# A change to a kernel

A Trainium2 kernel in raw Bass for eight cores. Each change is traced through the code before it is run; then its result is given, and at the end why.

## The inputs

From the reference program:

~~~python
D_MODEL = 2048
BATCH = 4
SEQ = 2048
DEPTH = 1
DEC_BATCH = 32
DEC_SEQ = 16
PAST_LEN = 4096
CHUNK = 64
Q_BLOCK = 128
EPS = 1e-6
MLA_HEADS = 8
Q_LORA = 512
KV_LORA = 512
NOPE_DIM = 128
ROPE_DIM = 64
V_DIM = 128
ROPE_THETA = 10000.0
MLA_SCALE = (NOPE_DIM + ROPE_DIM) ** -0.5
GLA_HEADS = 4
GLA_DK = 128
GLA_DV = 256
GATE_RANK = 16
GATE_TAU = 16.0
MLA_WIDTH = MLA_HEADS * V_DIM
GLA_WIDTH = GLA_HEADS * GLA_DV
MIX_WIDTH = MLA_WIDTH + GLA_WIDTH
IN_SPLITS = (Q_LORA, KV_LORA, ROPE_DIM, GLA_HEADS * GLA_DK, GLA_HEADS * GLA_DK, GLA_WIDTH, GATE_RANK, GLA_WIDTH)
D_IN = Q_LORA + KV_LORA + ROPE_DIM + 2 * GLA_HEADS * GLA_DK + GLA_WIDTH + GATE_RANK + GLA_WIDTH
D_FF = -(-8 * D_MODEL // (3 * 256)) * 256
PLE_DIM = 256
def setup_inputs(seed: int = 0) -> dict:
    key = jax.random.key(seed)
    ks = jax.random.split(key, 32)
    def nrm(k, shape, scale):
        return jax.random.normal(k, shape, jnp.float32) * scale
    def gain(k, n):
        return 1.0 + 0.05 * jax.random.normal(k, (DEPTH, n), jnp.float32)
    return {
        "x_prompt": nrm(ks[0], (BATCH, SEQ, D_MODEL), 1.0),
        "x_sample": nrm(ks[1], (DEC_BATCH, DEC_SEQ, D_MODEL), 1.0),
        "cache_ckv": nrm(ks[2], (DEPTH, DEC_BATCH, PAST_LEN, KV_LORA), 1.0),
        "cache_krope": nrm(ks[3], (DEPTH, DEC_BATCH, PAST_LEN, ROPE_DIM), 1.0),
        "state_gla": nrm(ks[4], (DEPTH, DEC_BATCH, GLA_HEADS, GLA_DK, GLA_DV), 2.0),
        "p_prompt": nrm(ks[5], (DEPTH, BATCH, SEQ, PLE_DIM), 1.0),
        "p_sample": nrm(ks[6], (DEPTH, DEC_BATCH, DEC_SEQ, PLE_DIM), 1.0),
        "g_pre_mix": gain(ks[7], D_MODEL),
        "w_in": nrm(ks[8], (DEPTH, D_MODEL, D_IN), D_MODEL ** -0.5),
        "g_q": gain(ks[9], Q_LORA),
        "w_uq": nrm(ks[10], (DEPTH, Q_LORA, MLA_HEADS * (NOPE_DIM + ROPE_DIM)), Q_LORA ** -0.5),
        "w_uk": nrm(ks[11], (DEPTH, KV_LORA, MLA_HEADS, NOPE_DIM), KV_LORA ** -0.5),
        "g_kv": gain(ks[12], KV_LORA),
        "w_ga": nrm(ks[13], (DEPTH, GATE_RANK, GLA_HEADS * GLA_DK), GATE_RANK ** -0.5),
        "b_ga": nrm(ks[14], (DEPTH, GLA_HEADS * GLA_DK), 0.1),
        "w_uv": nrm(ks[15], (DEPTH, KV_LORA, MLA_HEADS, V_DIM), KV_LORA ** -0.5),
        "g_gla": gain(ks[16], GLA_DV),
        "w_out": nrm(ks[17], (DEPTH, MIX_WIDTH, D_MODEL), MIX_WIDTH ** -0.5),
        "g_post_mix": gain(ks[18], D_MODEL),
        "g_pre_ffn": gain(ks[19], D_MODEL),
        "w_gate": nrm(ks[20], (DEPTH, D_MODEL, D_FF), D_MODEL ** -0.5),
        "w_up": nrm(ks[21], (DEPTH, D_MODEL, D_FF), D_MODEL ** -0.5),
        "w_down": nrm(ks[22], (DEPTH, D_FF, D_MODEL), D_FF ** -0.5),
        "g_post_ffn": gain(ks[23], D_MODEL),
        "w_ple": nrm(ks[24], (DEPTH, PLE_DIM, D_MODEL), PLE_DIM ** -0.5),
        "w_ple_gate": nrm(ks[25], (DEPTH, D_MODEL, D_MODEL), D_MODEL ** -0.5),
    }
~~~

## The kernel

This version passes the check below. Parts that the changes do not touch are left out, as marked.

~~~python
import numpy as np
import concourse.bass as bass
import concourse.mybir as mybir
from concourse.bass_utils import run_bass_kernel_spmd
from contextlib import ExitStack
F32 = mybir.dt.float32
BF16 = mybir.dt.bfloat16
AF = mybir.ActivationFunctionType
ALU = mybir.AluOpType
D = 2048
NOWN = 1088
NNAT = 2112
# ... lines 13 to 17 left out
LINE = 64
class Arena:
# ... lines 20 to 23 left out
    def at(self, off, shape, dt):
        es = 2 if dt == BF16 else 4
        n = int(np.prod(shape))
        nb = (n * es + LINE - 1) // LINE * LINE
        assert off % LINE == 0 and off + nb <= self.nbytes, (off, nb)
        ap = self.t[:, off // 4:(off + nb) // 4]
# ... lines 30 to 36 left out
        self.end = off + nb
# ... lines 38 to 44 left out
class ConstPack:
# ... lines 46 to 49 left out
    def add(self, name, arr):
# ... lines 51 to 54 left out
        self.cols.append(a)
        self.n += arr.shape[1]
    def pack(self):
        return np.ascontiguousarray(np.concatenate(self.cols, axis=1))
# ... lines 59 to 63 left out
def build_consts(p):
# ... lines 65 to 70 left out
    cb.add("ident", np.eye(128))
# ... lines 72 to 75 left out
    cb.add("ind3", np.concatenate([u >= 0, u < 64, u >= 64], axis=1) / 16)
# ... lines 77 to 85 left out
    ropek = np.concatenate([c, c, -s, s], axis=1).reshape(17, 128, 128).transpose(1, 0, 2).reshape(128, 17 * 128)
# ... lines 87 to 89 left out
    ropeq[0:64, 0:NOWN] = np.concatenate([c, c], axis=1).T
    ropeq[0:64, NOWN:] = np.concatenate([-s, s], axis=1).T
    return cf, cb, np.ascontiguousarray(ropek), ropeq
def build_program(cf_off, cf_n, cb_off, cb_n):
# ... lines 94 to 134 left out
    with ExitStack() as st:
        sem = lambda name: st.enter_context(nc.semaphore(name))
        sems = lambda name, n: [sem(f"{name}{i}") for i in range(n)]
        A = Arena(nc, st, 207 * 1024)
        bank_t = [st.enter_context(nc.psum_tensor(f"ps{i}", [128, 512], F32)) for i in range(8)]
        PS = [b[:, :] for b in bank_t]
        PSB = [b[:, :].bitcast(BF16) for b in bank_t]
# ... lines 142 to 146 left out
        D_RING = D_X + 95744
# ... lines 148 to 153 left out
        ckvT = A.alloc((4, NNAT), BF16)
        kgT = A.alloc((NNAT,), BF16)
# ... lines 156 to 165 left out
        ident = lambda T: cbv("ident", T, 0, T)
# ... lines 167 to 180 left out
        a_self, d_self = sem("act_step"), sem("dve_step")
# ... lines 182 to 188 left out
        def dve_step(inst):
            n_self["dve"] += 1
            inst.then_inc(d_self, 1)
            return n_self["dve"]
# ... lines 193 to 259 left out
        def keys_transposed(e, G):
# ... lines 261 to 264 left out
            for j in range(ns):
                i = e.transpose(out=PSB[7][0:80, j * 128:j * 128 + T], in_=kgb_r[G % 2][0:T, j, :], identity=ident(T))
# ... lines 267 to 326 left out
        def pa_act(e):
# ... lines 328 to 339 left out
            for G, (s0, ns, T) in enumerate(GRP):
# ... lines 341 to 347 left out
                if G < 4:
                    k = act_step(e.copy(out=lnv[:, 2 * G * 128:(2 * G + 2) * 128].rearrange("p (a t) -> p a t", t=128),
                               in_=rb.rearrange("p (a two t) -> p a two t", two=2, t=128)[:, :, 1, :]))
                else:
                    k = act_step(e.copy(out=lnv[:, 1024:1088], in_=rb))
                e.wait_ge(a_self, k)
                e.activation(out=rb, in_=rb, func=AF.Exp, scale=-0.5).then_inc(s_rb, 1)
# ... lines 355 to 364 left out
                e.activation(out=fnc[:, 0:w], in_=fnc[:, 0:w], func=AF.Exp, scale=-0.5).then_inc(s_fn, 1)
                for m in range(4):
                    e.wait_ge(s_cfd, 4 * G + m + 1)
                    e.copy(out=ckvT[:, m, s0 * 128:s0 * 128 + w], in_=cf_r[G % 2][m][:, 0:w]).then_inc(s_cb2, 1)
        def pa_dve(e):
            def gains(G, lo, hi):
                for s in range(GRP[G][0] + lo, GRP[G][0] + hi):
# ... lines 372 to 378 left out
            e.memset(kgT[64:96, :], 1.0).then_inc(s_init, 1)
# ... lines 380 to 382 left out
            for G, (s0, ns, T) in enumerate(GRP):
# ... lines 384 to 391 left out
                k = dve_step(e.tensor_copy(out=fnc[:, 0:w], in_=PS[5][:, 0:w]))
# ... lines 393 to 406 left out
                k = dve_step(e.tensor_copy(out=rcol[0:T, s0:s0 + ns], in_=PS[6][0:T, 400:400 + ns]))
# ... lines 408 to 413 left out
                for j in range(ns):
# ... lines 415 to 421 left out
                    k = dve_step(e.scalar_tensor_tensor(out=rts[0:T, j, 32:64], in0=P[:, 0:32], scalar=r, in1=tab[:, 96:128],
# ... lines 423 to 425 left out
                k = dve_step(e.tensor_tensor(out=krf[0:T, 0:ns, :], in0=rtc[0:T, 0:ns, :], in1=rts[0:T, 0:ns, :], op=ALU.add))
# ... lines 427 to 429 left out
                e.tensor_copy(out=kgT[0:80, s0 * 128:s0 * 128 + w], in_=PSB[7][0:80, 0:w]).then_inc(s_kgT, 1)
# ... lines 431 to 455 left out
        for s in range(17):
# ... lines 457 to 459 left out
            if own(s):
                PR.append(("q", s))
# ... lines 462 to 506 left out
        def g_pe(e):
# ... lines 508 to 514 left out
            def gate(s):
# ... lines 516 to 519 left out
                e.matmul(PS[3][0:T, :], lhsT=kgT[64:81, s * 128:s * 128 + T], rhs=WGA[64:81, :], start=True, stop=True,
# ... lines 521 to 542 left out
            def turn_qk(s):
# ... lines 544 to 548 left out
                for x, part in enumerate((kt_r[s % 2], qt)):
                    for h in range(4):
                        c = (x * 4 + h) * T
                        i = e.transpose(out=PSB[5][:, c:c + T], in_=part[0:T, h * 128:(h + 1) * 128], identity=ident(T))
# ... lines 553 to 594 left out
            def update(s, lo=0, hi=None):
# ... lines 596 to 598 left out
                for i_ in range(lo, n_up(s) if hi is None else hi):
                    ring_wait(e, ("u", s, i_))
                    for h in (2 * (i_ % 2), 2 * (i_ % 2) + 1):
                        l = kt_r[s % 2][0:T, h * 128:(h + 1) * 128] if s < 16 else khm[0:T, i_ // 2, h * 128:(h + 1) * 128]
                        i = e.matmul(pbank(("u", s, i_))[:, h % 2 * 256:(h % 2 + 1) * 256], lhsT=l,
# ... lines 604 to 661 left out
        def g_act(e):
            def gate(s):
# ... lines 664 to 669 left out
                k = act_step(e.activation(out=ab[0:T, :], in_=ab[0:T, :], func=AF.Exp, scale=-1.0))
                e.wait_ge(a_self, k)
                e.activation(out=ab[0:T, :], in_=ab[0:T, :], func=AF.Ln, bias=1.0).then_inc(s_ln, 1)
            def decay(s):
# ... lines 674 to 677 left out
                i = e.activation(out=E2[0:T, :], in_=d, func=AF.Exp, scale=1.0 if s % 2 == 0 and s < 16 else -1.0)
                if own(s):
                    if s > 1:
                        e.wait_ge(s_qt, n_own(s) - 1)
                    i = e.activation(out=E1[0:T, :], in_=d, func=AF.Exp)
                if s == 16:
                    i = e.activation(out=E3[0:T, :], in_=PS[6][0:T, :], func=AF.Exp)
# ... lines 685 to 690 left out
                e.activation(out=eb_r[s % 2][:, 0:12 if s < 16 else 16], in_=PS[3][:, 0:12 if s < 16 else 16],
                             func=AF.Exp).then_inc(s_eb, 1)
# ... lines 693 to 697 left out
            def turned(s):
# ... lines 699 to 702 left out
                e.copy(out=kq[:, 0:w], in_=PSB[5][:, 0:w]).then_inc(s_kq, 1)
# ... lines 704 to 719 left out
            def out_rms(s):
# ... lines 721 to 724 left out
                e.activation(out=rso[:, 0:w], in_=rso[:, 0:w], func=AF.Exp, scale=-0.5).then_inc(s_rso, 1)
# ... lines 726 to 755 left out
        def g_dve(e):
            def gate(s):
# ... lines 758 to 761 left out
                k = dve_step(e.scalar_tensor_tensor(out=la[0:T, :], in0=PS[3][0:T, :], scalar=0.0, in1=ab[0:T, :], op0=ALU.min,
                                                    op1=ALU.subtract))
                e.wait_ge(d_self, k)
                k = dve_step(e.tensor_copy(out=lah[0:T, :], in_=la[0:T, :]))
                e.wait_ge(d_self, k)
                e.tensor_tensor(out=lal[0:T, :], in0=la[0:T, :], in1=lah[0:T, :], op=ALU.subtract).then_inc(s_la, 1)
            def k_decay(s):
# ... lines 769 to 777 left out
                k = dve_step(e.tensor_scalar(out=rcm[0:T, :], in0=cfv("rowm_s", T), scalar1=rcol[0:T, s:s + 1], scalar2=None,
# ... lines 779 to 806 left out
            def state_add(s, lo=0, hi=None):
                e.wait_ge(s_eb, s + 1)
                for i_ in range(lo, n_up(s) if hi is None else hi):
                    key = ("u", s, i_)
                    e.wait_ge(s_p, p_at[key] + 1)
                    if i_ == 0 and s >= 1:
                        e.wait_ge(s_S, n_S(s - 1, 1))
                    if s < 16 and i_ == 0:
# ... lines 815 to 818 left out
                    if s == 16 and i_ % 2 == 0:
                        e.wait_ge(s_sm[i_ // 2], 16)
                    for h in (2 * (i_ % 2), 2 * (i_ % 2) + 1):
                        if s < 16:
                            S_f, c = Sst, 3 * h + (1 if own(s) else 0)
                        else:
                            S_f, c = Ssm[i_ // 2], 4 * h + i_ // 2
# ... lines 826 to 872 left out
        q_nopeT = A.at(wk_at, (8, NOWN), BF16)
        q_ropeT = A.at(wk_at + 17408, (8, NOWN), BF16)
# ... lines 875 to 916 left out
        def own_latents(e, lo, hi):
            for v in range(lo, hi):
# ... lines 919 to 934 left out
        def own_squares(e, lo, hi):
            for v in range(lo, hi):
# ... lines 937 to 939 left out
                if m == 0:
# ... lines 941 to 943 left out
                    e.activation(out=vv[:, 0:N], in_=lnv[:, t0:t0 + N], func=AF.Exp).then_inc(s_rsq, 1)
                e.activation(out=sqb[:, m, 0:N], in_=pbank(("c", v))[:, 0:N], func=AF.Square).then_inc(s_bf, 1)
        def own_rms(e, gi):
# ... lines 947 to 950 left out
            e.activation(out=fq[:, 0:N], in_=fq[:, 0:N], func=AF.Exp, scale=-0.5).then_inc(s_cqr, 1)
        def own_copies(e, lo, hi):
            for v in range(lo, hi):
# ... lines 954 to 1008 left out
        def q_act(e):
            e.wait_ge(s_rsq, 3)
            e.activation(out=rsq, in_=lnv, func=AF.Exp, scale=-0.5).then_inc(s_rsq, 1)
# ... lines 1012 to 1017 left out
            for n in range(24):
                t0, N = OG[n // 8]
                e.wait_ge(s_p, p_at[("n", n)] + 1)
                e.copy(out=q_nopeT[:, n % 8, t0:t0 + N], in_=pbank(("n", n))[:, 0:N]).then_inc(s_bf, 1)
        def q_dve(e):
            def r_scale(v):
                t0, N = OG[v % 3]
                e.wait_ge(s_p, p_at[("r", v)] + 1)
                if v >= 2:
                    e.wait_ge(s_silr, v - 1)
                e.tensor_tensor(out=tr_r[v % 2][:, 0:N], in0=pbank(("r", v))[:, 0:N], in1=rsq[:, t0:t0 + N],
                                op=ALU.mult).then_inc(s_tr2, 1)
            own_var(e, 2)
            own_normed(e, 2)
            e.wait_ge(s_rsq, 4)
            e.wait_ge(s_mx, 9)
            r_scale(0)
            for v in range(24):
                f, (t0, N) = v // 3, OG[v % 3]
                if v < 23:
                    r_scale(v + 1)
                e.wait_ge(s_silr, v + 1)
                m = mixT[:, 8 + f, t0:t0 + N]
                e.scalar_tensor_tensor(out=m, in0=sgb_r[v % 2][:, 0:N], scalar=GV[:, 36 + f % 2:37 + f % 2], in1=m,
                                       op0=ALU.mult, op1=ALU.mult).then_inc(s_rg, 1)
            e.wait_ge(s_rope, 32)
            e.wait_ge(s_cqn, 3)
            for n in range(24):
                gi, h = n // 8, n % 8
                t0, N = OG[gi]
                e.wait_ge(s_px, n + 1)
                px, pxr = PS[4 + n % 2 * 2][0:64, 0:N], PS[5 + n % 2 * 2][0:64, 0:N]
                ta, tb = ta_r[n % 2]
                if n >= 2:
                    e.wait_ge(s_qr, n - 1)
                dve_step(e.tensor_tensor(out=ta[0:64, 0:N], in0=px, in1=ROPQ[0:64, 0, t0:t0 + N], op=ALU.mult))
                k = dve_step(e.tensor_tensor(out=tb[0:64, 0:N], in0=pxr, in1=ROPQ[0:64, 1, t0:t0 + N], op=ALU.mult))
                e.wait_ge(d_self, k)
                e.tensor_tensor(out=q_ropeT[0:64, h, t0:t0 + N], in0=ta[0:64, 0:N], in1=tb[0:64, 0:N],
                                op=ALU.add).then_inc(s_qr, 1)
        q_end = wk_at + 34816
        A.top = XT0
        WUK = A.alloc((4, 1024), BF16)
        WUV = A.alloc((4, 1024), BF16)
        K_r = A.ring(2, (2048,), BF16)
        V_r = A.ring(2, (16, 128), BF16)
        ctok_r = A.ring(4, (4, 512), BF16)
        ct_at = A.top
        cT_r = A.ring(3, (4, 512), BF16)
        WUKT = A.at(ct_at, (8, 512), BF16)
        assert A.top <= D_RING - 1024
        krT_r = [A.at(D_RING - 1024, (512,), BF16), A.at(q_end, (512,), BF16)]
        A.top = D_RING + 14 * 4096
        krT_r.append(A.alloc((512,), BF16))
        P_r = A.ring(4, (512,), BF16)
        rl = A.alloc((512,), F32)
        q_s = A.alloc((4, 4, 128), BF16)
        q_m = A.alloc((4, 128), BF16)
        ckvn = A.alloc((512,), BF16)
        Ps_r = A.ring(2, (512,), BF16)
        Pn = A.alloc((4, 64), BF16)
        pTs_r = A.ring(2, (512,), BF16)
        acc = A.alloc((512,), F32)
# ... lines 1081 to 1086 stand in the diff
        is_masked = lambda a, s: s % 2 == 1 and s // 2 >= 4 * (a % 2)
        n_masked = lambda t: sum(1 for x in SETS[:t + 1] if is_masked(*x))
        q_cols = lambda a, s: slice(a % 2 * 512 + lo_of(a, s), a % 2 * 512 + 512)
        def expand_after(a, s):
            return s // 2 if a % 2 == 1 and s % 2 == 1 and a < 15 else None
        def step_after(a, s):
            x = 5 * (a // 2)
            x += 0 if a % 2 == 0 and s == 7 else (1 + s // 4 if a % 2 == 1 and s % 4 == 3 else 100)
            return x if x < 39 else None
        NG = 36
        W_SLOT = [0, 10, 11, 12, 13, 1, 2, 3, 6, 7, 8, 4, 5, 9, 14, 15]
# ... lines 1098 to 1108 stand in the diff
            if x is not None:
                if 0 <= x - 1 < NG:
                    ring_use.append(("S", x - 1))
                if 0 <= x - 2 < NG:
                    tr_use.append(("PT", x - 2))
                if x >= 11 and (x - 11) % 9 == 0:
                    tr_use.append(("OT", (x - 11) // 9))
        v_at = {k: v for v, k in enumerate(ring_use)}
        u_at = {k: u for u, k in enumerate(tr_use)}
        s_wuk, s_wuv, s_wukt = sem("wuk_loaded"), sem("wuv_loaded"), sem("wukT_loaded")
        s_qlat, s_qs, s_qm = sem("qlat_done"), sem("qlat_ready"), sem("q_new_ready")
        s_ex, s_exK, s_exV = sem("expanded"), sem("K_ready"), sem("V_ready")
        s_sc, s_exp, s_msk, s_pv, s_fin = sem("scores_done"), sem("exp_ready"), sem("masked"), sem("pv_done"), sem("mla_mixed")
        s_ct, s_T, s_tA, s_tD = sems("cache_loaded", 4), sem("transposed"), sem("trans_copied_act"), sem("trans_copied_dve")
        s_cT = sems("cacheT_loaded", 3)
        s_ssc, s_nb, s_sP, s_al = sem("smp_scores_done"), sem("smp_max_ready"), sem("smp_exp_ready"), sem("smp_alpha_ready")
# ... lines 1125 to 1133 stand in the diff
                e.wait_ge(s_sP, k[1] + 1)
            elif k[2] < 4:
                e.wait_ge(s_exK, 4 * k[1] + k[2] + 1)
            else:
                e.wait_ge(s_exV, 4 * k[1] + k[2] - 3)
        def trans_ready(e, u):
            e.wait_ge(s_tA if u % 2 == 0 else s_tD, u // 2 + 1)
        def c_pool(e):
            e.wait_ge(s_rg, 24)
            e.wait_ge(s_gst, 80)
            e.dma_start(out=WUKT, in_=w_ukT.rearrange("p (h c) -> p h c", c=512)).then_inc(s_wukt, 16)
            e.dma_start(out=WUK, in_=w_uk.rearrange("(k p) n -> p k n", p=128)).then_inc(s_wuk, 16)
            e.dma_start(out=WUV, in_=w_uv.rearrange("(k p) n -> p k n", p=128)).then_inc(s_wuv, 16)
            for c in range(32):
                if c == 0:
                    e.wait_ge(s_qlat, 4)
                if c >= 3:
                    e.wait_ge(s_ssc, g_of(c - 3) + 1)
                e.dma_start(out=cT_r[c % 3], in_=c_ft[c].rearrange("p (k t) -> p k t", k=4)).then_inc(s_cT[c % 3], 16)
                e.dma_start(out=krT_r[c % 3][0:64, :], in_=c_rt[c]).then_inc(s_cT[c % 3], 16)
                if c >= 4:
                    e.wait_ge(s_pvs, g_of(c - 4) + 1)
                e.dma_start(out=ctok_r[c % 4], in_=c_tok[c].rearrange("p (r n) -> p r n", r=4)).then_inc(s_ct[c % 4], 16)
            for d in range(11):
                if d == 5:
                    e.wait_ge(s_pv, SETS.index((13, 15)) + 1)
                e.dma_start(out=A.at(D_RING + W_SLOT[d] * 4096, (16, 128), BF16),
                            in_=w_out_t[d].rearrange("p (k c) -> p k c", c=128)).then_inc(s_wl[W_SLOT[d]], 16)
        def c_pe(e):
# ... lines 1163 to 1169 stand in the diff
                                     start=c == 0, stop=c == 3, skip_group_check=True)
                        continue
                    for j in range(4):
                        b = (k - 4) * 4 + j
                        i = e.matmul(ps[:, j * 128:(j + 1) * 128], lhsT=ckvT[:, c, b * 128:(b + 1) * 128],
                                     rhs=WUV[:, c, h * 128:(h + 1) * 128], start=c == 0 and j == 0, stop=c == 3,
                                     skip_group_check=True)
                i.then_inc(s_ex, 1)
            def scores(t):
                a, s = SETS[t]
                v, h, lo = v_at[("sc", t)], a // 2, lo_of(a, s)
# ... lines 1181 to 1189 stand in the diff
                h, lo, last = a // 2, lo_of(a, s), s == 8 * (a % 2) + 7
                if is_masked(a, s):
                    e.wait_ge(s_msk, n_masked(t))
                else:
                    e.wait_ge(s_exp, t + 1)
                if s == 0:
                    e.wait_ge(s_exV, 4 * (h + 1))
                    if a:
                        e.wait_ge(s_fin, a)
                p = P_r[t % 4][:, lo:512]
                e.matmul(PS[3][:, lo:512], lhsT=V_r[h % 2][:, s, :], rhs=p, start=s == 0, stop=last, skip_group_check=True)
# ... lines 1201 to 1210 stand in the diff
                if 0 <= g < NG:
                    e.wait_ge(s_sP, g + 1)
                    if g % 9 == 0:
                        trans(("PT", g), [(64, 0)], [Pn[:, g // 9, :]])
                    else:
                        trans(("PT", g), [(128, kb * 128) for kb in range(4)],
                              [Ps_r[g % 2][:, kb * 128:(kb + 1) * 128] for kb in range(4)])
                s_ = (x - 11) // 9 if x >= 11 and (x - 11) % 9 == 0 else None
                if s_ is not None:
                    e.wait_ge(s_son, s_ + 1)
                    trans(("OT", s_), [(128, c * 128) for c in range(4)], [onb_s[:, c * 128:(c + 1) * 128] for c in range(4)])
                g = x - 1
                if 0 <= g < NG:
                    v, q = v_at[("S", g)], g // 9
                    ring_free(e, v)
# ... lines 1226 to 1242 stand in the diff
                    trans_ready(e, u_at[("PT", g)])
                    if g:
                        e.wait_ge(s_acc, g)
                    if g >= 10 and (g - 10) % 9 == 0:
                        e.wait_ge(s_uvA, (g - 10) // 9 + 1)
                    if g % 9 == 0:
                        e.matmul(PS[7], lhsT=pTs_r[g % 2][0:64, 0:128], rhs=ckvn[0:64, :], start=True, stop=True,
                                 skip_group_check=True).then_inc(s_pvs, 1)
                    else:
                        c = chunk_of(g)
                        e.wait_ge(s_ct[c % 4], 16 * (c // 4 + 1))
                        for kb in range(4):
                            i = e.matmul(PS[7], lhsT=pTs_r[g % 2][:, kb * 128:(kb + 1) * 128],
                                         rhs=ctok_r[c % 4][:, kb, :], start=kb == 0, stop=kb == 3,
                                         skip_group_check=True)
                        i.then_inc(s_pvs, 1)
                if s_ is not None:
                    trans_ready(e, u_at[("OT", s_)])
                    if x - 2 < NG:
                        e.wait_ge(s_acc, x - 1)
                    for h in range(8):
                        for c in range(4):
                            i = e.matmul(PS[7][:, h * 16:(h + 1) * 16], lhsT=WUV[:, c, h * 128:(h + 1) * 128],
                                         rhs=oT[:, c, h * 16:(h + 1) * 16], start=h == 0 and c == 0, stop=h == 7 and c == 3,
                                         skip_group_check=True)
                    i.then_inc(s_uv, 1)
            e.wait_ge(s_bf, 36)
            e.wait_ge(s_qr, 24)
# ... lines 1271 to 1277 stand in the diff
                i = e.transpose(out=PSB[2][0:64, c * 128:(c + 1) * 128], in_=ckvT[:, c, 2048:2112], identity=ident(128))
            i.then_inc(s_qlat, 1)
            e.wait_ge(s_wuk, 16)
            e.wait_ge(s_wuv, 16)
# ... lines 1282 to 1293 stand in the diff
                if step_after(a, s) is not None:
# ... lines 1295 to 1301 stand in the diff
                return pTs_r[k[1] % 2][0:64, 0:128], bank[0:64, 0:128]
            return pTs_r[k[1] % 2], bank[:, 0:512]
        def trans_of_step(x):
            us = [u_at[("PT", x - 2)]] if 0 <= x - 2 < NG else []
            return us + ([u_at[("OT", (x - 11) // 9)]] if x >= 11 and (x - 11) % 9 == 0 else [])
        def c_act(e):
            def exp_set(t):
                a, s = SETS[t]
                lo, v = lo_of(a, s), v_at[("sc", t)]
# ... lines 1311 to 1321 stand in the diff
                        e.wait_ge(s_T, u + 1)
                        o, i = trans_out(u)
# ... lines 1324 to 1330 stand in the diff
                        e.activation(out=Pn[:, q, q * 16:q * 16 + 16], in_=ps[:, 0:16], func=AF.Exp, scale=MLA_SCALE, bias=nb,
                                     accum_out=rsc[:, g:g + 1]).then_inc(s_sP, 1)
                    else:
                        e.activation(out=Ps_r[g % 2], in_=ps, func=AF.Exp, scale=MLA_SCALE, bias=nb,
                                     accum_out=rsc[:, g:g + 1]).then_inc(s_sP, 1)
                        e.activation(out=alc[:, g:g + 1], in_=nbc[:, g - 1:g], func=AF.Exp, scale=-1.0,
                                     bias=nb).then_inc(s_al, 1)
                if x >= 11 and (x - 11) % 9 == 0:
                    s_ = (x - 11) // 9
                    e.wait_ge(s_uv, s_ + 1)
                    e.copy(out=mixT[:, 0:8, 1024 + 16 * s_:1040 + 16 * s_],
                           in_=PS[7][:, 0:128].rearrange("p (a b) -> p a b", b=16)).then_inc(s_uvA, 1)
# ... lines 1343 to 1357 stand in the diff
                if step_after(a, s) is not None:
                    sample_step(step_after(a, s))
            e.wait_ge(s_pv, NS)
            e.copy(out=junk[:, 0:1], in_=GV[:, 0:1]).then_inc(stage_end["act"], 1)
        def c_dve(e):
            def mask_set(t):
                a, s = SETS[t]
                if is_masked(a, s):
                    p = P_r[t % 4][:, lo_of(a, s):lo_of(a, s) + 128]
                    e.wait_ge(s_exp, t + 1)
                    e.tensor_tensor(out=p, in0=p, in1=cbv("matt"),
                                    op=ALU.mult).then_inc(s_msk, 1)
# ... lines 1370 to 1376 stand in the diff
                e.wait_ge(d_self, k)
                e.tensor_tensor(out=mixT[:, a // 2, a % 2 * 512:a % 2 * 512 + 512], in0=PS[3], in1=rl,
                                op=ALU.mult).then_inc(s_fin, 1)
            def sample_step(x):
                for u in trans_of_step(x):
                    if u % 2 == 1:
                        e.wait_ge(s_T, u + 1)
                        o, i = trans_out(u)
                        e.tensor_copy(out=o, in_=i).then_inc(s_tD, 1)
                g = x - 1
# ... lines 1387 to 1393 stand in the diff
                                        op0=ALU.mult).then_inc(s_nb, 1)
                    else:
                        e.wait_ge(s_nb, g)
                        e.tensor_scalar(out=nbc[:, g:g + 1], in0=mxc[:, g:g + 1], scalar1=-MLA_SCALE,
                                        scalar2=nbc[:, g - 1:g], op0=ALU.mult, op1=ALU.min).then_inc(s_nb, 1)
                g = x - 2
                if not 0 <= g < NG:
                    return
                e.wait_ge(s_pvs, g + 1)
                if g % 9 == 0:
                    k = dve_step(e.tensor_copy(out=lc[:, g:g + 1], in_=rsc[:, g:g + 1]))
                    e.tensor_copy(out=acc, in_=PS[7]).then_inc(s_acc, 1)
                    return
                e.wait_ge(s_al, n_alpha(g))
                e.wait_ge(s_acc, g)
                k = dve_step(e.tensor_scalar(out=lc[:, g:g + 1], in0=lc[:, g - 1:g], scalar1=alc[:, g:g + 1],
                                             scalar2=rsc[:, g:g + 1], op0=ALU.mult, op1=ALU.add))
                e.scalar_tensor_tensor(out=acc, in0=acc, scalar=alc[:, g:g + 1], in1=PS[7], op0=ALU.mult,
                                       op1=ALU.add).then_inc(s_acc, 1)
                if g % 9 == 8:
                    e.wait_ge(d_self, k)
                    k = dve_step(e.reciprocal(out=lc[:, g:g + 1], in_=lc[:, g:g + 1]))
                    e.wait_ge(d_self, k)
                    e.wait_ge(s_acc, g + 1)
                    e.tensor_scalar(out=onb_s, in0=acc, scalar1=lc[:, g:g + 1], scalar2=None, op0=ALU.mult).then_inc(s_son, 1)
            e.wait_ge(s_bf, 36)
            e.wait_ge(s_qr, 24)
            e.memset(Pn, 0.0).then_inc(s_qm, 1)
            e.tensor_copy(out=q_m[0:64].rearrange("p s (h t) -> p s h t", t=16),
                          in_=q_ropeT[0:64, 0:8, 1024:1088].rearrange("p h (s t) -> p s h t", t=16)).then_inc(s_qm, 1)
            e.wait_ge(s_qlat, 5)
# ... lines 1425 to 1435 stand in the diff
                if k is not None and k >= 4:
                    v_copy(a // 2 + 1, k)
                if step_after(a, s) is not None:
                    sample_step(step_after(a, s))
            e.wait_ge(s_fin, 16)
            e.memset(rl[:, 0:1], 0.0).then_inc(stage_end["dve"], 1)
        RING = D_RING
        XT = D_X
        slot = lambda s: A.at(RING + s * 4096, (16, 128), BF16)
        fT = mixT
        actA = A.at(XT, (44, 512), BF16)
        actB = A.at(XT + 45056, (44, 576), BF16)
        xr_r = [A.at(XT + o, (576,), F32) for o in (7168, 9472, 11776, 23296)]
        sq_r = [A.at(XT + 14080 + i * 1152, (576,), BF16) for i in range(4)]
        sqh_r = [A.at(XT + 18688 + i * 1152, (576,), BF16) for i in range(4)]
        hA = A.at(XT + 26112, (16, 512), F32)
        hB = A.at(XT + 58880, (16, 576), F32)
        foA = A.at(mix_at, (16, 512), F32)
        foB = A.at(RING + 7 * 4096, (16, 576), F32)
        rs = A.at(RING + 65536, (1088,), F32)
        sg_r = [A.at(RING + 65536 + 4352 + i * 2048, (512,), F32) for i in range(2)]
        sq2_r = [A.at(RING + 65536 + 4352 + i * 1024, (512,), BF16) for i in range(4)]
        h2A = A.at(XT, (16, 512), BF16)
        hr_r = [A.at(RING + 65536 + 8448 + i * 2304, (576,), F32) for i in range(2)]
        hr_r += [A.at(XT + 16384 + i * 2304, (576,), F32) for i in range(3)]
        wpl = A.at(XT + 23296, (2, 2048), BF16)
        pT = A.at(XT + 31488, (2, NOWN), BF16)
        h2B = A.at(XT + 45056, (16, 576), BF16)
        pg_x = [A.at(XT + 35840 + i * 4096, (16, 128), BF16) for i in range(2)]
        pg_x += [A.at(XT + 63488 + i * 4096, (16, 128), BF16) for i in range(7)]
        COL = {"A": slice(0, 512), "B": slice(512, 1024), "R": slice(1024, 1088)}
        WID = {"A": 512, "B": 512, "R": 64}
        SUMB = {"A": 5, "B": 6, "R": 7}
        abr = lambda lo, hi: [(d, c) for d in range(lo, hi) for c in "ABR"]
        skew = lambda lo, hi: [(d, "A") for d in range(lo, hi)] + [(d, c) for d in range(lo, hi) for c in "BR"]
        WS, FS, PG0 = 0, 7, 10
        WSEQ = abr(0, WS) + skew(WS, 16)
        FSEQ = skew(0, FS) + abr(FS, 44)
        DSEQ = abr(0, 14) + skew(14, 16)
        GSEQ = skew(0, PG0) + abr(PG0, 16)
        non_r = lambda seq, ix: sum(1 for _, c in seq[:ix + 1] if c != "R")
        t_wo, t_gu = lambda d: d, lambda m, x: 16 + 2 * m + x
        t_dn, t_pg = lambda d, q: 104 + 3 * d + q, lambda d: 152 + d
        KQ = [16, 16, 12]
        place = [W_SLOT[t % 16] for t in range(104)] + [t % 7 for t in range(48)]
        before = [max([u for u in range(t) if place[u] == place[t]], default=-1) for t in range(152)]
        nth = [w_loads_before(place[t]) + sum(1 for u in range(t + 1) if place[u] == place[t]) for t in range(152)]
        pg_slot = {d: (6 if d == 2 else d - 3) for d in range(2, 9)}
        pg_occ = {d: (t_dn(13, 2) if d == 2 else t_dn(14, 0) + d - 3) for d in range(2, 9)}
        pg_own = {0: 0, 1: 1, **{d: d - 7 for d in range(9, 16)}}
        pgw = lambda d: slot(pg_slot[d]) if d in pg_slot else pg_x[pg_own[d]]
        last_A = lambda seq: max(ix for ix, (d, c) in enumerate(seq) if c == "A")
        s_plw = sem("ple_loaded")
        n_loads = lambda p: w_loads_before(p) + sum(1 for t in range(152) if place[t] == p)
        s_wd, s_om, s_ev, s_sum = sem("d_w_done"), sem("out_done"), sem("out_copied"), sem("sum_done")
        s_rs, s_h, s_hsq, s_hsum, s_f = sem("rstd_ready"), sem("h_ready"), sem("h_squared"), sem("h_sum_done"), sem("f_ready")
        s_xr, s_hst = sems("res_loaded", 5), sem("h_stored")
        s_ff, s_silu, s_gu = sem("ff_done"), sem("silu_ready"), sem("gated_ready")
        s_om2, s_ev2, s_sum2, s_h2, s_h2b = (sem("down_done"), sem("down_copied"), sem("sum2_done"), sem("h2_ready"),
                                             sem("h2_bf16"))
        s_g, s_sig, s_gz, s_y, s_ys = sem("pg_done"), sem("sig_ready"), sem("pg_free"), sem("y_ready"), sem("y_stored")
        hview = lambda n: hA[:, n, :] if n < 16 else hB[:, n - 16, :]
# ... lines 1498 to 1557 left out
        def d_pe(e):
            def sums_at(seq, ix):
                lo = max([x for x in range(ix) if seq[x][1] != "R"], default=0)
                return range(lo, ix)
# ... lines 1562 to 1577 left out
            e.wait_ge(s_exp, NS)
# ... lines 1579 to 1601 left out
            for ix, (m, c) in enumerate(FSEQ):
# ... lines 1603 to 1609 left out
                for x, ps in ((0, g), (1, u)):
# ... lines 1611 to 1613 left out
                    for k in range(16):
                        i = e.matmul(ps, lhsT=slot(place[t])[:, k, :], rhs=fT[:, k, COL[c]], start=k == 0 and (x == 0 or c != "R"),
# ... lines 1616 to 1665 left out
        def d_act(e):
            def rstd(parts, lo, hi):
                for bank, c0, w in parts:
                    k = act_step(e.activation(out=rs[:, c0:c0 + w], in_=PS[bank][:, 0:w], func=AF.Ln, scale=1.0 / D, bias=EPS))
                e.wait_ge(a_self, k)
                e.activation(out=rs[:, lo:hi], in_=rs[:, lo:hi], func=AF.Exp, scale=-0.5).then_inc(s_rs, 1)
# ... lines 1672 to 1681 left out
            def evac(seq, ix, view, om, w_done, ring, done, copied):
# ... lines 1683 to 1687 left out
                ps = PS[ix % 5][:, 0:WID[c]]
                e.copy(out=outA(view, d, c), in_=ps)
                if ix >= len(ring):
                    e.wait_ge(done, ix - len(ring) + 1)
                e.activation(out=ring[ix % len(ring)][:, 0:WID[c]], in_=ps, func=AF.Square).then_inc(copied, 1)
# ... lines 1693 to 1725 left out
            def h2_cast(n):
                e.wait_ge(s_h2, n + 1)
                e.copy(out=h2view(n), in_=foview(n)).then_inc(s_h2b, 1)
# ... lines 1729 to 1751 left out
        def d_dve(e):
            def scaled(n, view, g0, r):
                e.wait_ge(s_rs, r)
                return dve_step(e.scalar_tensor_tensor(out=view(n), in0=view(n), scalar=GV[:, g0 + n % 16:g0 + n % 16 + 1],
# ... lines 1756 to 1762 left out
            def h_tiles(lo, hi, r):
                k = scaled(lo, hview, 38, r)
                for n in range(lo, hi):
# ... lines 1766 to 1768 left out
            def h2_tiles(lo, hi, r):
                k = scaled(lo, foview, 54, r)
                for n in range(lo, hi):
# ... lines 1772 to 1774 left out
            def f_tiles(lo, r):
                e.wait_ge(s_rs, r)
                for n in range(lo, lo + 16):
# ... lines 1778 to 1854 left out
def _prep_inputs(inp):
# ... lines 1856 to 1864 left out
    gvec = np.concatenate([g("g_pre_mix").reshape(16, 128).T, g("g_pre_ffn").reshape(16, 128).T,
                           g("g_q").reshape(4, 128).T, g("g_gla").reshape(2, 128).T,
                           g("g_post_mix").reshape(16, 128).T, g("g_post_ffn").reshape(16, 128).T,
                           g("g_kv").reshape(4, 128).T], axis=1)
# ... lines 1869 to 1871 left out
    w_rot = np.concatenate([w_uq[:, :, 160:192], w_uq[:, :, 128:160]], axis=2).reshape(512, 512)
    tiles = lambda w, k, n: f32(w.reshape(k, 128, n, 128).transpose(2, 1, 0, 3).reshape(n, 128, k * 128))
    w_gu = np.stack([tiles(g("w_gate"), 16, 44), tiles(g("w_up"), 16, 44)], axis=1).reshape(88, 128, 2048)
    shared = {
# ... lines 1876 to 1879 left out
        "w_kg_t": rows(np.concatenate([w_in[:, 1024:1088], w_in[:, 3136:3152]], axis=1)),
        "w_uq_t": rows(np.concatenate([w_uq.reshape(512, 1536), w_rot], axis=1)),
        "w_ukT": f32(g("w_uk").transpose(2, 1, 0).reshape(128, 4096)),
        "w_uk": f32(g("w_uk").reshape(512, 1024)), "w_uv": f32(g("w_uv").reshape(512, 1024)),
        "w_ga": f32(np.concatenate([g("w_ga"), g("b_ga")[None, :]], axis=0)),
# ... lines 1885 to 1888 left out
    for c in range(8):
# ... lines 1890 to 1897 left out
        m["x_ownT"] = f32(np.concatenate([blocks[own].reshape(1024, D), xs_c], axis=0).T)
        m["p_ownT"] = f32(np.concatenate([pp[b].reshape(16, 128, 256)[own].reshape(1024, 256),
                                          psm[4 * c:4 * c + 4].reshape(64, 256)], axis=0).T)
# ... lines 1901 to 1909 left out
        maps.append(m)
# ... lines 1911 to 1918 left out
def kernel(**inp):
# ... lines 1920 to 1922 left out
    R = res.results
# ... lines 1924 to 1949 left out
~~~

## The check

Each version is built for the chip and then run in the instruction-level simulator with its race detector on. The run must end, and the outputs must be finite and agree with the reference within bounds. A version can fail by a data race, a semaphore race, a deadlock, NaN or inf, wrong values, a read of memory that it has not written, or a refusal by the build. The simulator fills memory that was never written with NaN and refuses most reads of bytes that still belong to an earlier tile.

## Change 1, to the kernel above

~~~diff
--- before.py
+++ after.py
@@ -1081,6 +1081,7 @@
         onb_s = A.alloc((512,), BF16)
         oT = A.alloc((4, 128), BF16)
         mxc, nbc, alc, rsc, lc = (A.alloc((40,), F32) for _ in range(5))
+        SC = [PS[b] for b in (0, 1, 2, 6)]
         SETS = [(a, s) for a in range(16) for s in range(8 * (a % 2) + 8)]
         NS = len(SETS)
         lo_of = lambda a, s: max(0, s // 2 - 4 * (a % 2)) * 128
@@ -1098,11 +1099,11 @@
         chunk_of = lambda g: 8 * (g // 9) + g % 9 - 1
         g_of = lambda c: 9 * (c // 8) + c % 8 + 1
         n_alpha = lambda g: g - g // 9
-        ring_use = [("ex", 0, k) for k in range(8)] + [("sc", 0), ("sc", 1)]
+        ring_use = [("ex", 0, k) for k in range(8)] + [("sc", 0), ("sc", 1), ("sc", 2)]
         tr_use = []
         for t, (a, s) in enumerate(SETS):
-            if t + 2 < NS:
-                ring_use.append(("sc", t + 2))
+            if t + 3 < NS:
+                ring_use.append(("sc", t + 3))
             if expand_after(a, s) is not None:
                 ring_use.append(("ex", a // 2 + 1, expand_after(a, s)))
             x = step_after(a, s)
@@ -1125,9 +1126,9 @@
         s_pvs, s_acc, s_son, s_uv, s_uvA = (sem("smp_pv_done"), sem("smp_acc_ready"), sem("smp_on_ready"), sem("smp_uv_done"),
                                            sem("smp_mixed"))
         def ring_free(e, v):
-            if v < 3:
+            if v < 4:
                 return
-            k = ring_use[v - 3]
+            k = ring_use[v - 4]
             if k[0] == "sc":
                 e.wait_ge(s_exp, k[1] + 1)
             elif k[0] == "S":
@@ -1163,7 +1164,7 @@
             def expand(h, k):
                 v = v_at[("ex", h, k)]
                 ring_free(e, v)
-                ps = PS[v % 3]
+                ps = SC[v % 4]
                 for c in range(4):
                     if k < 4:
                         i = e.matmul(ps, lhsT=WUK[:, c, h * 128:(h + 1) * 128], rhs=ckvT[:, c, k * 512:(k + 1) * 512],
@@ -1181,9 +1182,9 @@
                 ring_free(e, v)
                 e.wait_ge(s_exK, 4 * (h + 1))
                 ks = slice(s * 128, (s + 1) * 128)
-                e.matmul(PS[v % 3][:, lo:512], lhsT=K_r[h % 2][:, ks], rhs=q_nopeT[:, h, q_cols(a, s)], start=True, stop=False,
+                e.matmul(SC[v % 4][:, lo:512], lhsT=K_r[h % 2][:, ks], rhs=q_nopeT[:, h, q_cols(a, s)], start=True, stop=False,
                          skip_group_check=True)
-                e.matmul(PS[v % 3][:, lo:512], lhsT=kgT[0:64, ks], rhs=q_ropeT[0:64, h, q_cols(a, s)], start=False,
+                e.matmul(SC[v % 4][:, lo:512], lhsT=kgT[0:64, ks], rhs=q_ropeT[0:64, h, q_cols(a, s)], start=False,
                          stop=True, skip_group_check=True).then_inc(s_sc, 1)
             def pv(t):
                 a, s = SETS[t]
@@ -1201,10 +1202,10 @@
                 e.matmul(PS[4][:, lo:512], lhsT=cbv("ones0") if s == 0 else ones, rhs=p, start=s == 0, stop=last, skip_group_check=True).then_inc(s_pv, 1)
             def trans(key, outs, ins):
                 u = u_at[key]
-                if u >= 2:
-                    trans_ready(e, u - 2)
+                if u >= 1:
+                    trans_ready(e, u - 1)
                 for o, i_ in zip(outs, ins):
-                    i = e.transpose(out=PSB[5 + u % 2][0:o[0], o[1]:o[1] + 128], in_=i_, identity=ident(128))
+                    i = e.transpose(out=PSB[5][0:o[0], o[1]:o[1] + 128], in_=i_, identity=ident(128))
                 i.then_inc(s_T, 1)
             def sample_step(x):
                 g = x - 2
@@ -1226,17 +1227,17 @@
                     if g % 9 == 0:
                         new = slice(2048 + 16 * q, 2064 + 16 * q)
                         for c in range(4):
-                            e.matmul(PS[v % 3][:, 0:16], lhsT=q_s[:, c, q, :], rhs=ckvT[:, c, new], start=c == 0, stop=False,
+                            e.matmul(SC[v % 4][:, 0:16], lhsT=q_s[:, c, q, :], rhs=ckvT[:, c, new], start=c == 0, stop=False,
                                      skip_group_check=True)
-                        e.matmul(PS[v % 3][:, 0:16], lhsT=q_m[0:64, q, :], rhs=kgT[0:64, new], start=False, stop=True,
+                        e.matmul(SC[v % 4][:, 0:16], lhsT=q_m[0:64, q, :], rhs=kgT[0:64, new], start=False, stop=True,
                                  skip_group_check=True).then_inc(s_ssc, 1)
                     else:
                         c = chunk_of(g)
                         e.wait_ge(s_cT[c % 3], 32 * (c // 3 + 1))
                         for k in range(4):
-                            e.matmul(PS[v % 3], lhsT=q_s[:, k, q, :], rhs=cT_r[c % 3][:, k, :], start=k == 0, stop=False,
+                            e.matmul(SC[v % 4], lhsT=q_s[:, k, q, :], rhs=cT_r[c % 3][:, k, :], start=k == 0, stop=False,
                                      skip_group_check=True)
-                        e.matmul(PS[v % 3], lhsT=q_m[0:64, q, :], rhs=krT_r[c % 3][0:64, :], start=False, stop=True,
+                        e.matmul(SC[v % 4], lhsT=q_m[0:64, q, :], rhs=krT_r[c % 3][0:64, :], start=False, stop=True,
                                  skip_group_check=True).then_inc(s_ssc, 1)
                 g = x - 2
                 if 0 <= g < NG:
@@ -1271,7 +1272,7 @@
             e.wait_ge(s_wukt, 16)
             for c in range(4):
                 for h in range(8):
-                    i = e.matmul(PS[3 + c][:, h * 64:(h + 1) * 64], lhsT=WUKT[:, h, c * 128:(c + 1) * 128],
+                    i = e.matmul(PS[(3, 4, 5, 7)[c]][:, h * 64:(h + 1) * 64], lhsT=WUKT[:, h, c * 128:(c + 1) * 128],
                                  rhs=q_nopeT[:, h, 1024:1088], start=h == 0, stop=h == 7, skip_group_check=True)
                 i.then_inc(s_qlat, 1)
             for c in range(4):
@@ -1282,12 +1283,12 @@
             e.wait_ge(s_qm, 3)
             for k in range(8):
                 expand(0, k)
-            scores(0)
-            scores(1)
+            for t in range(3):
+                scores(t)
             e.wait_ge(s_qs, 4)
             for t, (a, s) in enumerate(SETS):
-                if t + 2 < NS:
-                    scores(t + 2)
+                if t + 3 < NS:
+                    scores(t + 3)
                 pv(t)
                 if expand_after(a, s) is not None:
                     expand(a // 2 + 1, expand_after(a, s))
@@ -1295,7 +1296,7 @@
                     sample_step(step_after(a, s))
         def trans_out(u):
             k = tr_use[u]
-            bank = PSB[5 + u % 2]
+            bank = PSB[5]
             if k[0] == "OT":
                 return oT, bank[:, 0:512].rearrange("p (a b) -> p a b", b=128)
             if k[1] % 9 == 0:
@@ -1311,11 +1312,11 @@
                 e.wait_ge(s_sc, t + 1)
                 if t >= 4:
                     e.wait_ge(s_pv, t - 3)
-                e.activation(out=P_r[t % 4][:, lo:512], in_=PS[v % 3][:, lo:512], func=AF.Exp,
+                e.activation(out=P_r[t % 4][:, lo:512], in_=SC[v % 4][:, lo:512], func=AF.Exp,
                              scale=MLA_SCALE).then_inc(s_exp, 1)
             def k_copy(h, k):
                 e.wait_ge(s_ex, 8 * h + k + 1)
-                e.copy(out=K_r[h % 2][:, k * 512:(k + 1) * 512], in_=PS[v_at[("ex", h, k)] % 3]).then_inc(s_exK, 1)
+                e.copy(out=K_r[h % 2][:, k * 512:(k + 1) * 512], in_=SC[v_at[("ex", h, k)] % 4]).then_inc(s_exK, 1)
             def sample_step(x):
                 for u in trans_of_step(x):
                     if u % 2 == 0:
@@ -1324,7 +1325,7 @@
                         e.copy(out=o, in_=i).then_inc(s_tA, 1)
                 g = x - 1
                 if 0 <= g < NG:
-                    ps, nb = PS[v_at[("S", g)] % 3], nbc[:, g:g + 1]
+                    ps, nb = SC[v_at[("S", g)] % 4], nbc[:, g:g + 1]
                     e.wait_ge(s_nb, g + 1)
                     if g % 9 == 0:
                         q = g // 9
@@ -1343,15 +1344,15 @@
             for c in range(4):
                 e.wait_ge(s_qlat, c + 1)
                 e.copy(out=q_s[:, c].rearrange("p s (h t) -> p s h t", t=16),
-                       in_=PS[3 + c].rearrange("p (h s t) -> p s h t", s=4, t=16)).then_inc(s_qs, 1)
+                       in_=PS[(3, 4, 5, 7)[c]].rearrange("p (h s t) -> p s h t", s=4, t=16)).then_inc(s_qs, 1)
             e.wait_ge(s_qm, 2)
             for k in range(4):
                 k_copy(0, k)
-            exp_set(0)
-            exp_set(1)
+            for t in range(3):
+                exp_set(t)
             for t, (a, s) in enumerate(SETS):
-                if t + 2 < NS:
-                    exp_set(t + 2)
+                if t + 3 < NS:
+                    exp_set(t + 3)
                 k = expand_after(a, s)
                 if k is not None and k < 4:
                     k_copy(a // 2 + 1, k)
@@ -1370,7 +1371,7 @@
             def v_copy(h, k):
                 e.wait_ge(s_ex, 8 * h + k + 1)
                 e.tensor_copy(out=V_r[h % 2][:, (k - 4) * 4:(k - 3) * 4, :],
-                              in_=PS[v_at[("ex", h, k)] % 3].rearrange("p (a b) -> p a b", b=128)).then_inc(s_exV, 1)
+                              in_=SC[v_at[("ex", h, k)] % 4].rearrange("p (a b) -> p a b", b=128)).then_inc(s_exV, 1)
             def finish(a, t):
                 e.wait_ge(s_pv, t + 1)
                 k = dve_step(e.reciprocal(out=rl, in_=PS[4]))
@@ -1387,7 +1388,7 @@
                 if 0 <= g < NG:
                     w = 16 if g % 9 == 0 else 512
                     e.wait_ge(s_ssc, g + 1)
-                    k = dve_step(e.reduce_max(out=mxc[:, g:g + 1], in_=PS[v_at[("S", g)] % 3][:, 0:w], axis=mybir.AxisListType.X))
+                    k = dve_step(e.reduce_max(out=mxc[:, g:g + 1], in_=SC[v_at[("S", g)] % 4][:, 0:w], axis=mybir.AxisListType.X))
                     e.wait_ge(d_self, k)
                     if g % 9 == 0:
                         e.tensor_scalar(out=nbc[:, g:g + 1], in0=mxc[:, g:g + 1], scalar1=-MLA_SCALE, scalar2=None,
@@ -1425,11 +1426,11 @@
             e.tensor_copy(out=ckvn[0:64, :], in_=PSB[2][0:64, 0:512]).then_inc(s_qm, 1)
             for k in range(4, 8):
                 v_copy(0, k)
-            mask_set(0)
-            mask_set(1)
+            for t in range(3):
+                mask_set(t)
             for t, (a, s) in enumerate(SETS):
-                if t + 2 < NS:
-                    mask_set(t + 2)
+                if t + 3 < NS:
+                    mask_set(t + 3)
                 if s == 8 * (a % 2) + 7:
                     finish(a, t)
                 k = expand_after(a, s)
~~~

### Trace

1. Hunks in order.
 - `SC = [PS[b] for b in (0, 1, 2, 6)]`: a list of PSUM views, with no new bytes.
 - `ring_use`: three scores ahead, then `("sc", t + 3)`.
 - `ring_free`: depth 3 becomes 4.
 - `expand`, `scores` and the sample scores: `PS[v % 3]` becomes `SC[v % 4]`.
 - `trans` and `trans_out`: banks 5 and 6 become bank 5 only, and the wait is on `u - 1`.
 - The q latents, and the ACT copy of them: banks 3,4,5,6 become 3,4,5,7.
 - Loops in `c_pe`, `c_act`, `c_dve`: lookahead 3.
 - Readers `exp_set`, `k_copy`, `v_copy`, `reduce_max`, and the sample exponentials: `SC[... % 4]`.

2. Does any writer or reader keep the old index? Writers of ring banks are `expand`, `scores` (two matmuls) and the sample scores (four matmuls). Readers are `exp_set`, `k_copy`, `v_copy`, `sample_step` on ACT, and `reduce_max` on DVE. Each appears in the diff with `SC` and `% 4`. Both `5 + u % 2` places change together, and both `PS[3 + c]` places use `(3, 4, 5, 7)[c]`. The sides agree.

3. Does the order of `ring_use` match issue order on PE? PE issues expand(0,0..7), scores 0,1,2, then per t: scores(t+3), pv(t), expand, sample step. The list is eight "ex", sc0..sc2, then per t sc(t+3), ex, S. Sets 0..2 come from the head and 3..NS-1 from the loop, whose last append is at t = NS-4. Every key is present exactly once.

4. First trips of the ring.
 - v=0..3: K parts into banks 0,1,2,6, with no wait.
 - v=4: `ring_use[0]` is ("ex",0,0), so it waits s_exK>=1, raised by `k_copy(0,0)`, which reads SC[0]. v=5..7 wait for s_exK 2..4.
 - v=8 (sc0): ("ex",0,4), k=4, so s_exV >= 4*0+4-3 = 1. sc1 and sc2 wait for 2 and 3.
 - v=11 (sc3, t=0): s_exV>=4.
 - ACT runs four k_copies and then exp 0,1,2. DVE runs four v_copies and then masks. Neither needs PE beyond what has been issued.

5. Is bank 6 free when v=3 writes it? Its previous user is the rotary pair `PS[4 + n % 2 * 2]`, with n odd giving banks 6 and 7. DVE reads both, then `e.wait_ge(d_self, k)` precedes the `s_qr` increment. PE starts the stage with `e.wait_ge(s_qr, 24)`. The latents no longer touch bank 6, so no reader remains.

6. Bank 7 now holds latent c=3. The same `s_qr` 24 covers its earlier DVE reads. ACT copies it out under `s_qs`. Its next writer is the sample PV at step x=2, after PE's `e.wait_ge(s_qs, 4)`. Banks 3, 4 and 5 are next written by pv(0) and the first `trans`, also after that wait. Expand and scores 0..2, which precede the wait, touch only 0,1,2,6. Bank 2's transposed keys are read into ckvn before `e.wait_ge(s_qm, 3)`, which precedes expand(0,0).

7. Could one bank for transposes let u overwrite an uncopied u-1? `trans_ready(e, u - 1)`: for u=1, s_tA>=1; for u=2, s_tD>=1; for u=3, s_tA>=2. Even u are copied by ACT and odd u by DVE, each with its own counter, so counts are exact. The copy of u waits `s_T` u+1, and trans(u) follows completion of copy u-1. ACT and DVE therefore never read bank 5 together, which matters because the Trainium skill's PSUM page says even two reads of one bank and quadrant by different engines collide.

8. Does that stricter wait deadlock where one step holds two transposes? At x=11 PE issues PT for g=9 (u=9, DVE), then OT 0 (u=10, ACT), which waits s_tD>=5. DVE copies u=9 first in its `sample_step(11)`, needing only s_T>=10, already issued on PE. DVE reaches that step after `mask_set(t+3)`, `finish` and `v_copy`, all fed by work PE issued earlier in the iteration. ACT may meanwhile wait for s_T>=11, and DVE does not depend on that copy to do u=9. The chain moves. At x=20 the order is PT 18 (u=19) and OT 1 (u=20): the same parity. x=38 holds only an OT, whose predecessor was copied at step 37.

9. Deadlock over lookahead 3 with four P slots? `exp_set(t+3)` waits `s_pv >= t`, meaning pv(0..t-1), all issued before scores(t+3). Slot (t+3)%4 last held set t-1, so the guard also closes the overwrite, and pv(t-1) had waited for its mask. pv(t) needs exp(t) or its mask, handled at an earlier iteration. NS = 8*8+8*16 = 192; the last lookahead is t=188, giving set 191.

10. A crowded ring: ... sc(t+2), ex, S, sc(t+3). Four back from sc(t+3) is at latest sc(t+1) or an item between sc(t+1) and sc(t+2). All of these belong to earlier iterations, and ACT and DVE can drain them without later PE work: S needs `s_nb`, which needs `s_ssc`. S at the end of an iteration looks back past ex and sc(t+3), again to earlier iterations. No cycle is found.

11. Release of an S bank: DVE's `reduce_max` completes through d_self before `s_nb`; ACT waits `s_nb`, and the exponential raises `s_sP`; PE waits on `s_sP`. Both readers are ordered ahead of the next write.

12. Head boundary. scores for s=0 of head h+1 now issue at (2h+1, 13). K needs `s_exK` 4*(h+2), whose last copy follows s=7, so it is ready. V part 7 is expanded after s=15, and the first wait on it is that of pv at the next iteration. At the boundary DVE runs `mask_set(t+3)`, s=2 and unmasked, and then `finish`, whose `s_pv` t+1 comes from an already issued pv. PE's `s_fin` wait is met.

13. Accumulation bits. The V expansion sets start only at c=0, j=0. That clears the whole bank, so j=1..3 at c=0 overwrite, as the skill's zero-region rule gives. Bank 6 has the same geometry, and no other group is open there.

14. Weights prefetched behind `SETS.index((13, 15)) + 1` on s_pv: reads of query columns by scores move only earlier, so this guard keeps its strength. Next stage: `e.wait_ge(s_exp, NS)` covers final score reads in bank 6; s_sP 36 and the last V copies were awaited by PE. The other waits on this stage's entry are partly left out.

15. Forecast: no fault found. The riskiest new access is the OT transpose into bank 5 straight after the PT in the same step, closed by `trans_ready(e, u - 1)`. Next is bank 6 joining the ring, closed by `e.wait_ge(s_qr, 24)` and `ring_free` at depth 4. The version should pass.

Verdict before the run: it passes the check (chance of passing: 91 in 100).

### Result

The version passed the check. It also gave the right result on a Trainium2 chip.

## Why change 1 passed

A near version failed with a data race:

~~~text
PsumBankConflict: PSUM bank conflict (core 0): PE WRITE(ps6) and the earlier Activation READ(ps6) both use PSUM bank 6, partitions 0-31, and nothing orders them: the earlier instruction is Activation instruction #394 and engine PE is only synchronized with Activation instructions through #390.
Prior Instruction I-16698 : ACT TensorCopy out=[dt.bfloat16@arena_set+99360:[[105984, 128], [1, 512]]] in=[dt.float32@ps6_set:[[512, 128], [16, 4], [64, 8], [1, 16]]]  update:S[qlat_ready]++1
[cut]
~~~

From that version to this one:

~~~diff
--- before.py
+++ after.py
@@ -1273,5 +1273,5 @@
             for c in range(4):
                 for h in range(8):
-                    i = e.matmul(PS[3 + c][:, h * 64:(h + 1) * 64], lhsT=WUKT[:, h, c * 128:(c + 1) * 128],
+                    i = e.matmul(PS[(3, 4, 5, 7)[c]][:, h * 64:(h + 1) * 64], lhsT=WUKT[:, h, c * 128:(c + 1) * 128],
                                  rhs=q_nopeT[:, h, 1024:1088], start=h == 0, stop=h == 7, skip_group_check=True)
                 i.then_inc(s_qlat, 1)
@@ -1345,5 +1345,5 @@
                 e.wait_ge(s_qlat, c + 1)
                 e.copy(out=q_s[:, c].rearrange("p s (h t) -> p s h t", t=16),
-                       in_=PS[3 + c].rearrange("p (h s t) -> p s h t", s=4, t=16)).then_inc(s_qs, 1)
+                       in_=PS[(3, 4, 5, 7)[c]].rearrange("p (h s t) -> p s h t", s=4, t=16)).then_inc(s_qs, 1)
             e.wait_ge(s_qm, 2)
             for k in range(4):
~~~

The riskiest point is bank 6 joining the score ring through `SC = [PS[b] for b in (0, 1, 2, 6)]`. `expand(0, 3)` has v=3, and `ring_free` returns at `if v < 4`, so it writes bank 6 with no ring wait. PE waits on `s_qs` itself only at `e.wait_ge(s_qs, 4)`, after all eight `expand` calls and `scores(0)` to `scores(2)`. The first wait that implies the latent copies is the one on `s_exK` in `expand(0, 4)`, one call too late. The earlier `e.wait_ge(s_qm, 3)` covers DVE work, not ACT's copies.

`PS[(3, 4, 5, 7)[c]]` keeps this sound. The c=3 latent sits in bank 7, which the sample PV next writes at x=2, after the `s_qs` wait. Banks 3, 4 and 5 are likewise rewritten only after it. Earlier readers of bank 6 are covered by `e.wait_ge(s_qr, 24)`.

The near version kept `PS[3 + c]`. Its message names ACT's read of ps6 incrementing `qlat_ready`, instruction #394, with PE synchronized only through #390. That is the c=3 copy into `q_s`. The PE write's id is cut, but the code leaves only `expand(0, 3)`: from v=4 on PE has waited on `s_exK`, which ACT raises after its four latent copies.

The rule is on the Trainium skill's PSUM page: accesses by two engines to one bank and quadrant need ordering, or the hardware raises a collision when they happen at the same time. The message applies it. The near version on a chip: not run.

The trace in hindsight. The forecast was right. Steps 5 and 6 decided it: the latents leave bank 6, and every bank they now use is rewritten only after `e.wait_ge(s_qs, 4)`. That is exactly the pair the near version raced on, though step 15 ranked the OT transpose into bank 5 first.

Recounted: u=9 and 10 at x=11 with `s_tD` at 5, u=19 and 20 at x=20, NS = 64 + 128 = 192, last lookahead t=188, and four items back in the crowded ring.

Step 14 rests partly on left-out lines at the next stage's entry. The simulator pass settles them for the checker, and the chip run gave the right result.

To carry over. When a PSUM bank joins a ring whose first trips have no wait, list the bank's earlier users in the same stage and check that the writer waits for their readers before its first write, not merely later in the queue.
